# A change to a kernel

A Trainium2 kernel in raw Bass. Each change is traced through the code before it is run; then its result is given, and at the end why.

## The inputs

From the reference program:

~~~python
D_MODEL = 1024
BATCH = 1
SEQ = 256
DEPTH = 2
DEC_BATCH = 8
DEC_SEQ = 4
PAST_LEN = 1024
PAGE_SIZE = 128
N_MIXERS = 2
N_CHUNK_LAYERS = (DEPTH + 1) // 2
N_ATTN_LAYERS = DEPTH // 2
CHUNK = 128
CHUNK_WIDTH = D_MODEL
CHUNK_GROUPS = 4
CHUNK_GROUP_DIM = CHUNK_WIDTH // CHUNK_GROUPS
HEAD_DIM = 128
N_HEADS = D_MODEL // HEAD_DIM
N_KV_HEADS = N_HEADS // 2
KV_GROUP = N_HEADS // N_KV_HEADS
ROT_DIM = HEAD_DIM // 4
ROPE_THETA = 500000.0
MOBA_BLOCK = 256
MOBA_TOP_K = 3
Q_BLOCK = 8
N_EXPERT_GROUPS = 4
EXPERTS_PER_GROUP = 4
N_EXPERTS = N_EXPERT_GROUPS * EXPERTS_PER_GROUP
TOP_K_IN_GROUP = 2
D_EXPERT = D_MODEL // 4
NORM_EPS = 1e-6
NEG_INF = -1e30
kernel_name = 'hybrid_chunkmlp_moba_hmoe_step'
~~~

The reference program's inputs, by name, type and shape:

~~~text
x_prompt: float32 [1, 256, 1024]
x_sample: float32 [8, 4, 1024]
cache_k: float32 [1, 80, 128, 4, 128]
cache_v: float32 [1, 80, 128, 4, 128]
page_table: int32 [8, 8]
norm1: float32 [2, 1024]
norm2: float32 [2, 1024]
a_w_in: float32 [1, 1024, 2048]
a_g_v: float32 [1, 1024]
a_w_s: float32 [1, 4, 128, 128]
a_b_s: float32 [1, 4, 128]
a_w_out: float32 [1, 1024, 1024]
b_w_qkv: float32 [1, 1024, 2048]
b_q_norm: float32 [1, 128]
b_k_norm: float32 [1, 128]
b_w_o: float32 [1, 1024, 1024]
moe_w_group: float32 [2, 1024, 4]
moe_b_group: float32 [2, 4]
moe_w_router: float32 [2, 1024, 16]
moe_b_router: float32 [2, 16]
moe_w_gate: float32 [2, 16, 1024, 256]
moe_w_up: float32 [2, 16, 1024, 256]
moe_w_down: float32 [2, 16, 256, 1024]
~~~

## The kernel

This version passes the check below. Parts that the changes do not touch are left out, as marked.

~~~python
from contextlib import ExitStack
import concourse.bass as bass
from concourse import mybir
F32 = mybir.dt.float32
I32 = mybir.dt.int32
BF16 = mybir.dt.bfloat16
ALU = mybir.AluOpType
ACT = mybir.ActivationFunctionType
AX = mybir.AxisListType
P = 128
EPS = 1e-6
NEG = -1e30
# ... lines 13 to 22 left out
def const_columns(T, TSA, TS):
    at, out = 0, {}
    for name, n in (("ident", P), ("keep_upper", P), ("causal_neg", P), ("cos", T), ("sin", T),
                    ("rotate", ROT), ("own_causal", TSA), ("own_neg", TSA * TSA // (GRP * TS)),
                    ("earlier", 16), ("later", 16), ("spread", TSA), ("before", P), ("limits", 4),
# ... lines 28 to 35 left out
    def link(self, ins):
        self.n += 1
        ins.then_inc(self.sem, 1)
        self.eng.wait_ge(self.sem, self.base + self.n)
def hybrid_step(nc, t, o):
    D = t["x_prompt"].shape[2]
    TP = t["x_prompt"].shape[1]
    NB, TS = t["x_sample"].shape[0:2]
    TSA = NB * TS
    T = TP + TSA
    DEPTH = t["norm1"].shape[0]
    KT = D // P
# ... lines 48 to 57 left out
    QC = NH * TS
    HR = GRP * G * TS
# ... lines 60 to 64 left out
    TG = GRP * TS
    assert t["cache_k"].shape[2] == P and QC * GRP == P and DEPTH == 2 and NE == EP * EP and BLK == EP
    tok = [(c * P, P) for c in range(CH)] + [(TP, TSA)]
    cols, NCONST = const_columns(T, TSA, TS)
    with ExitStack() as ctx:
# ... lines 70 to 73 left out
        PS = ctx.enter_context(nc.psum_tensor("PS", [P, 8, 512], F32))
        half_a = sb("half_a", [P, KT * D])
        half_b = sb("half_b", [P, KT * D])
        w_a = half_a[:, :].rearrange("p (k n) -> p k n", k=KT)
        w_b = half_b[:, :].rearrange("p (k n) -> p k n", k=KT)
# ... lines 79 to 101 left out
        xT = sb("xT", [P, KT, T])
        hT = sb("hT", [P, KT, T])
        zT = sb("zT", [P, 2 * KT, T])
        tokbuf = sb("tokbuf", [P, NT, D])
        sq = sb("sq", [P, KT, T])
        cst = sb("cst", [P, NCONST])
# ... lines 108 to 112 left out
        gain_rows = sb("gain_rows", [5 * KT + 2, P])
        gains = sb("gains", [P, 5 * KT + 2])
        std = sb("std", [P, 2, T])
        rec = sb("rec", [P, 2, T])
# ... lines 117 to 119 left out
        wsS = sb("wsS", [TSA, 4, TSA])
# ... lines 121 to 161 left out
        PnT = sb("PnT", [TSA, P])
        new_part = [sb(f"new_part{g}", [P, P]) for g in range(2)]
        Sn = sb("Sn", [P, TSA])
        Pn = sb("Pn", [P, TSA])
        logitsT = std[0:R5, 1, :]
        ws_in = ws_both[:, 0, :].rearrange("p (g s) -> p g s", g=4)
        wsT = ws_both[:, 1, :].rearrange("p (g s) -> p g s", g=4)
        bs_row = shared[0:1, 0:4 * T].rearrange("p (g n) -> p g n", g=4)
        cprod = shared[0:ROT, 0:2 * T].rearrange("p (s n) -> p s n", s=2)
        sprod = shared[0:ROT, 2 * T:4 * T].rearrange("p (s n) -> p s n", s=2)
        sq_flat = sq[:, :, :].rearrange("p k n -> p (k n)")
# ... lines 173 to 177 left out
        z_all = zT[:, :, :].rearrange("p k n -> p (k n)")
        v_heads = z_all[:, (NH + KV) * T:]
# ... lines 180 to 182 left out
        z_flat = zT[:, :, :].rearrange("p k n -> p (k n)")
# ... lines 184 to 195 left out
        last_in = [x[:, 0:KT * EF].rearrange("p (k n) -> p k n", k=KT) for x in (sq_flat, hT[:, :, :].rearrange("p k n -> p (k n)"))]
        last_down = tokbuf[:, 0:FB, :]
        x_rows = [half_a[:, n_item + c * D:n_item + (c + 1) * D] for c in range(2)] + [half_b[:, n_item:n_item + D]]
        h_dram = nc.dram_tensor("h_rows", [T, D], F32, kind="Internal").ap()
        y_dram = [nc.dram_tensor(f"y_rows{l}", [T, 2, D], F32, kind="Internal").ap() for l in range(DEPTH)]
        tok_tiles = [tokbuf[:, c, :] for c in range(NT)]
        ktok = tokbuf[:, :, 0:ROWK]
        vrow = tokbuf[:, :, ROWK:2 * ROWK]
        uT, vT = zT[:, 0:KT, :], zT[:, KT:2 * KT, :]
        ident = cst[:, cols["ident"]]
        keep_upper = cst[:, cols["keep_upper"]]
        causal_neg = cst[:, cols["causal_neg"]]
        cosT = cst[0:ROT, cols["cos"]]
        sinT = cst[0:ROT, cols["sin"]]
        rotate = cst[0:ROT, cols["rotate"]]
        own_causal = cst[0:TSA, cols["own_causal"]]
        own_neg = cst[:, cols["own_neg"]]
        earlier = cst[:, cols["earlier"]]
        later = cst[:, cols["later"]]
        spread = cst[0:TS, cols["spread"]]
        before = cst[:, cols["before"]]
        limits = cst[:, cols["limits"]]
        expert_tri = cst[:, cols["expert_tri"]]
# ... lines 219 to 227 stand in the diff
            ps pneg pexp pnorm pt pt_sb po po_sb
            kt kt_dve kt_act sc sn dbias dexp dnorm dpt dpt_act dpt_dve pv pv_sb new_v o_sb ot q_set
            y_sum y_out held y_sum_pool""".split()
        S = {n: sem("s_" + n) for n in names}
        E = [{n: sem(f"e{l}_{n}") for n in """slid planned xt xt_sb gu silued hid ht ht_sb dn y_sb hot tab idx moved
              in0 in1 w0 w1 wd0 wd1 sc0 sc1""".split()} for l in range(DEPTH)]
        s_pre = [sem(f"s_pre{u}") for u in range(2)]
        s_pre_down = [sem(f"s_pre_down{u}") for u in range(2)]
        s_own, s_own_down = sem("s_own"), sem("s_own_down")
        BUFS = 5
        def weights_of(l, q):
            kind, turns = ("e1", "p0", "e0", "p1", "own")[q % BUFS], q // BUFS + 1
            over = l * (LAST // BUFS) + turns
            if kind == "own":
                return last_in, last_down, s_own, 32 * over, s_own_down, 16 * over
            u = int(kind[1])
# ... lines 244 to 258 left out
        NORMS = [(xT, 0, hT), (vT, 4 * KT, vT), (xT, 2 * KT, hT), (xT, KT, hT), (xT, 3 * KT, hT)]
        Y_ORDER = [KT - 1] + list(range(KT - 1))
        def source_ready(eng, n, k):
            if n == 0:
                eng.wait_ge(S["xt_sb"], k + 1)
            elif n == 1:
                eng.wait_ge(S["z_sb"], k + 1)
            elif n == 2:
                eng.wait_ge(S["res"], k + 1)
            elif n == 3:
                eng.wait_ge(S["added"], Y_ORDER.index(k) + 1)
            else:
                eng.wait_ge(S["res"], KT + k + 1)
# ... lines 272 to 277 left out
                eng.dma_start(page_rows(home, j).rearrange("p (a n) -> p a n", a=1),
                              src[bass.ds(page, 1)].rearrange("a p n -> p a n")).then_inc(s_home[home][part], 16)
        units = [(a, c) for a in range(KV) for c in range(CH)]
        NU = len(units)
        NHF = 2 * NB
        PARTS = 2 * GRP
        SC_BANK = (6, 2)
        def u_of(q):
            return q % 2 if isinstance(q, int) else LAST % 2
        def upto(eng, s, n):
            if not isinstance(n, int) or n > 0:
                eng.wait_ge(s, n)
        block = ctx.enter_context(nc.Block())
        @block.sync
        def _(sp):
            def load(dst, src, s):
                sp.dma_start(dst, src).then_inc(s, 16)
# ... lines 295 to 311 stand in the diff
            for b in range(NB):
                load(bs_row[:, :, TP + b * TS:TP + (b + 1) * TS], t["a_b_s"][:, :, 0:TS], S["small_in"])
            for l in range(DEPTH):
                load(w_route[:, l, :, 0:EP], t["moe_w_group"][l].rearrange("(k p) n -> p k n", p=P), S["small_in"])
                load(w_route[:, l, :, EP:R5], t["moe_w_router"][l].rearrange("(k p) n -> p k n", p=P), S["small_in"])
                load(b_route[0:EP, l:l + 1], t["moe_b_group"][l:l + 1, :].rearrange("l n -> n l"), S["small_in"])
                load(b_route[EP:R5, l:l + 1], t["moe_b_router"][l:l + 1, :].rearrange("l n -> n l"), S["small_in"])
            load(pages[:, :], t["page_table"].rearrange("b (a n) -> a (b n)", a=1), S["pages_in"])
            def expert_in(l, e, dst, s):
                for f, name in enumerate(("moe_w_gate", "moe_w_up")):
                    load(dst[f].rearrange("p (h j) n -> p h (j n)", h=2),
                         t[name][l, bass.ds(e, 1)].rearrange("a (h p j) n -> p (a h) (j n)", h=2, p=P), s)
            def expert_down(l, e, dst, s):
                load(dst.rearrange("p (a k) n -> p a (k n)", a=1),
                     t["moe_w_down"][l, bass.ds(e, 1)].rearrange("a (p k) n -> p a (k n)", p=P), s)
            def expert(l, q, wait):
                w_in, w_down, s_in, _, s_down, _ = weights_of(l, q)
# ... lines 329 to 342 left out
            def experts(l):
# ... lines 344 to 359 left out
                hold(E[l]["xt_sb"], more + NE)
                for c, (at, m) in enumerate(tok):
                    for k, dst in enumerate((tokbuf, y_second)):
                        load(dst[0:m, c, :], y_dram[l][at:at + m, k, :], s_yb[c])
# ... lines 364 to 366 left out
            load(w_a, t["a_w_out"][0].rearrange("(k p) n -> p k n", p=P), S["w_out_in"])
# ... lines 368 to 370 left out
            sp.wait_ge(S["vtok_sb"], 2 * NT)
            sp.dma_start(o["chunk"].rearrange("l b t d -> (l b t) d"), tokbuf[0:TSA, CH, :]).then_inc(S["chunk_out"], 16)
            sp.wait_ge(S["proj"], KT)
            expert(0, 1, False)
            experts(0)
            for u in range(4):
                load(w_qkv_at[u], w_qkv[:, :, u * HALF:(u + 1) * HALF], s_home[QKV_HOME[u]][0])
            sp.wait_ge(S["pages_in"], 16)
# ... lines 379 to 384 left out
            sp.wait_ge(S["vtok_sb"], 3 * NT)
            for rows, src in (("kp", ktok), ("vp", vrow)):
                sp.dma_start(o[rows].rearrange("l a (c p) h d -> p (l a c) (h d)", p=P), src[:, 0:CH, :]).then_inc(S["rows_out"], 16)
            for rows, src in (("ks", ktok), ("vs", vrow)):
                sp.dma_start(o[rows].rearrange("l b t h d -> (l b t) (h d)"), src[0:TSA, CH, :]).then_inc(S["rows_out"], 16)
# ... lines 390 to 398 left out
            for u in range(2):
                sp.wait_ge(S["pv"], 3 + u)
                load(w_o_at[u], w_o[:, :, u * HALF:(u + 1) * HALF], s_home[O_HOME[u]][0])
# ... lines 402 to 405 left out
            sp.wait_ge(S["pv"], 8)
            expert(1, 0, False)
            sp.wait_ge(S["proj"], 2 * KT)
            expert(1, 3, False)
            experts(1)
            sp.wait_ge(S["y_sum"], 1)
            sp.wait_ge(S["y_sum_pool"], 1)
            sp.dma_start(o["yp"].rearrange("a (c p) d -> p (a c) d", p=P), tokbuf[:, 0:CH, :]).then_inc(S["y_out"], 16)
            sp.wait_ge(S["y_sum"], 2)
            sp.dma_start(o["ys"].rearrange("b t d -> (b t) d"), tokbuf[0:TSA, CH, :]).then_inc(S["y_out"], 16)
            sp.wait_ge(S["y_out"], 32)
            sp.wait_ge(S["rows_out"], 64)
            sp.wait_ge(S["chunk_out"], 16)
        @block.gpsimd
        def _(pool):
            for tile, value in ((ones, 1.0), (mean_d, 1.0 / D), (mean_h, 1.0 / P), (eps, EPS)):
# ... lines 422 to 428 stand in the diff
            pool.tensor_copy(holds[:, :], cst[0:1, cols["holds"]]).then_inc(S["fill"], 1)
            def experts(l):
                def hold(s, value):
                    pool.wait_ge(s, value)
                    pool.sem_inc(S["held"], 1)
                def gather(q, r, u):
                    pool.indirect_dma_start(out=x_slots[:, u, :], out_offset=None, in_=h_dram.rearrange("t (h n) -> (t h) n", h=2),
                                            in_offset=bass.IndirectOffsetOnAxis(ap=where[:, r, 0:1], axis=0),
                                            bounds_check=2 * T - 1, oob_is_err=False).then_inc(E[l][f"in{u}"], 16)
                def scatter(q, r, u):
                    pool.indirect_dma_start(out=y_dram[l].rearrange("t k (h n) -> (t k h) n", h=2),
                                            out_offset=bass.IndirectOffsetOnAxis(ap=where[:, r, 1:2], axis=0),
                                            in_=y_slots[:, u, :], in_offset=None,
                                            bounds_check=4 * T - 1, oob_is_err=False).then_inc(E[l][f"sc{u}"], 16)
                pool.wait_ge(S["hrows_sb"], 2 * NT * (l + 1))
                pool.dma_start(h_dram[0:TP, :].rearrange("(c p) d -> p c d", p=P), tokbuf[:, 0:CH, :]).then_inc(E[l]["sc0"], 16)
                pool.dma_start(h_dram[TP:T, :], tokbuf[0:TSA, CH, :]).then_inc(E[l]["sc1"], 16)
# ... lines 446 to 450 left out
                for q in range(LAST):
                    if q + 2 <= LAST:
                        pool.wait_ge(E[l]["idx"], 2 * q + 6)
                        pool.wait_ge(E[l]["xt"], q + 1)
# ... lines 455 to 462 left out
                with pool.Fori(0, more) as i:
                    q = i + LAST
                    hold(E[l]["idx"], 2 * q + 4)
                    hold(E[l]["xt"], q + 1)
# ... lines 467 to 477 left out
            pool.wait_ge(S["pages_in"], 16)
# ... lines 479 to 481 left out
            for h in range(LH):
# ... lines 483 to 485 left out
                pool.tensor_tensor(cprod[:, h % 2, :], zT[0:ROT, h, :], cosT, ALU.mult).then_inc(S["rcos"], 1)
# ... lines 487 to 492 left out
            pool.tensor_copy(qs[:, :].rearrange("p (b h t) -> p b h t", b=NB, h=NH),
                             zT[:, 0:NH, TP:T].rearrange("p h (b t) -> p b h t", b=NB)).then_inc(S["q_set"], 1)
            for g in range(NG):
# ... lines 496 to 499 left out
                for bb in range(GRP):
                    q = qs[:, (g * GRP + bb) * QC:(g * GRP + bb + 1) * QC].rearrange("p (a r) -> p a r", a=KV)
                    pool.tensor_copy(q_pad[g][:, bb, :, bb * G * TS:(bb + 1) * G * TS], q).then_inc(S["q_set"], 1)
# ... lines 503 to 520 left out
        def _(act):
            def ready_for(func):
                act.activation(spare[:, :], eps[:, :], func)
            def squares(n):
                ready_for(ACT.Sqrt)
                for k in range(KT):
                    source_ready(act, n, k)
                    act.activation(sq[:, k, :], NORMS[n][0][:, k, :], ACT.Square).then_inc(S["squared"], 1)
            def root(n):
                act.wait_ge(S["meansq"], n + 1)
                act.activation(std[:, 0, :], PS[:, 7, 0:T], ACT.Sqrt, bias=eps[:, :]).then_inc(S["rooted"], 1)
            def route(l):
                ready_for(ACT.Exp)
# ... lines 534 to 540 left out
            def experts(l):
# ... lines 542 to 544 left out
                    act.wait_ge(el["gu"], q + 1)
                    upto(act, el["hid"], q)
                    act.activation(silu, PS[0:SLOT, 2 + u_of(q), 0:EF], ACT.Silu).then_inc(el["silued"], 1)
                def out_rows(q, free):
                    u = u_of(q)
                    act.wait_ge(el["dn"], q + 1)
                    act.wait_ge(el[f"sc{u}"], free)
                    act.copy(y_slots[:, u, :], PS[:, 5 + u, :]).then_inc(el["y_sb"], 1)
                ready_for(ACT.Silu)
                for q in range(LAST):
                    gate(q)
                    if q >= 1:
                        out_rows(q - 1, scattered(q - 3)[1])
                out_rows(LAST - 1, scattered(LAST - 3)[1])
                more = act.value_load(n_more[0:1, 0:1], min_val=1, max_val=11)
                with act.Fori(0, more) as i:
                    q = i + LAST
# ... lines 562 to 572 stand in the diff
                    root(1)
            squares(2)
            root(2)
            route(0)
            act.wait_ge(S["chunk_out"], 16)
            rows("hrows", 0, tok_tiles, "hrows_sb")
            experts(0)
            squares(3)
            root(3)
            for i in range(LH + 1):
                if i < LH:
                    act.wait_ge(S["qkv_sb"], i + 1)
                    if i >= KT:
                        act.wait_ge(S["hms"], i - KT + 1)
                    act.activation(sq[:, i % KT, :], zT[:, i, :], ACT.Square).then_inc(S["hsq"], 1)
                if i >= 1:
# ... lines 589 to 592 left out
                    act.activation(std[:, h % 2, :], PS[:, 4 + h % 2, 0:T], ACT.Sqrt, bias=eps[:, :]).then_inc(S["hroot"], 1)
# ... lines 594 to 596 left out
            def past_probs(g):
# ... lines 598 to 600 left out
                for k in range(BLK):
                    w = slice(k * MOBA_BLOCK, (k + 1) * MOBA_BLOCK)
                    act.activation(Pd[:, w], scores[:, w], ACT.Exp, bias=dst[:, g, 16 + k:17 + k], scale=SCALE,
                                   accum_out=dst[:, g, 24 + k:25 + k]).then_inc(S["dexp"], 1)
                act.activation(Pn[:, :], Sn[:, :], ACT.Exp, bias=dst[:, g, 15:16], scale=SCALE,
# ... lines 606 to 609 left out
            def past_out(g):
                act.wait_ge(S["pv"], (g + 1) * GRP)
                act.activation(o_rows[g], PS[:, SC_BANK[g], :], ACT.Identity, scale=dst[:, g, 33:34]).then_inc(S["o_sb"], 1)
            act.wait_ge(S["chunk_out"], 16)
            ready_for(ACT.Exp)
            for i in range(NHF + 2):
# ... lines 616 to 630 left out
                if 0 <= u < NU:
# ... lines 632 to 634 left out
                    for k in range(G):
                        last = act.activation(prob[:, u % 2, k * w:(k + 1) * w], PS[:, 2 + u % 2, k * w:(k + 1) * w], ACT.Exp,
                                              bias=stat[:, 1, u, k:k + 1], scale=SCALE, accum_out=stat[:, 2, u, k:k + 1])
# ... lines 638 to 646 left out
            squares(4)
# ... lines 648 to 654 left out
        def _(dve):
            chain = Chain(dve, S["dve_step"])
            def norm(n):
                src, col, dest = NORMS[n]
                dve.wait_ge(S["rooted"], n + 1)
                chain.link(dve.reciprocal(rec[:, 0, :], std[:, 0, :]))
                for k in range(KT):
                    dve.scalar_tensor_tensor(out=dest[:, k, :], in0=src[:, k, :], scalar=gains[:, col + k:col + k + 1],
                                             in1=rec[:, 0, :], op0=ALU.mult, op1=ALU.mult).then_inc(S["normed"], 1)
            def project(first):
                for ob in range(KT):
                    dve.wait_ge(S["proj"], first + ob + 1)
                    dve.tensor_tensor(xT[:, ob, :], PS[:, 4 + ob % 3, 0:T], xT[:, ob, :], ALU.add).then_inc(S["res"], 1)
            def ranks(link, values, n):
# ... lines 669 to 675 left out
                dve.tensor_tensor(cmp_ge[:, 0:n, :], cmp_ge[:, 0:n, :], earlier.unsqueeze(1).to_broadcast(bc), ALU.mult)
                link(dve.tensor_tensor(cmp_gt[:, 0:n, :], cmp_gt[:, 0:n, :], later.unsqueeze(1).to_broadcast(bc), ALU.mult))
                link(dve.tensor_tensor(cmp_ge[:, 0:n, :], cmp_ge[:, 0:n, :], cmp_gt[:, 0:n, :], ALU.add))
                link(dve.tensor_reduce(rank[:, 0:n, :], ge, AX.X, ALU.add))
            def route(l):
                link = chain.link
                dve.wait_ge(S["logits"], l + 1)
                dve.tensor_scalar(logitsT, PS[0:R5, 6, 0:T], b_route[:, l:l + 1], None, ALU.add).then_inc(S["biased"], 1)
# ... lines 684 to 687 left out
                link(dve.tensor_copy(lg[0:TSA, full:NR, :], pl[0:TSA, full:NR, :]))
# ... lines 689 to 693 left out
                link(dve.scalar_tensor_tensor(out=wsel[:, :, :], in0=rank[:, :, :], scalar=2.0, in1=ex[:, :, :],
                                              op0=ALU.is_lt, op1=ALU.mult))
                dve.tensor_reduce(s_two[:, :], wsel[:, :, :], AX.X, ALU.add)
                link(dve.tensor_reduce(s_all[:, :], ex[:, :, :], AX.X, ALU.add))
                dve.reciprocal(s_two[:, :], s_two[:, :])
                link(dve.reciprocal(s_all[:, :], s_all[:, :]))
# ... lines 700 to 703 left out
                link(dve.scalar_tensor_tensor(out=fac[:, :, :], in0=rank5[:, :, 0, :], scalar=1.0, in1=two5[:, :, 1:5],
                                              op0=ALU.is_lt, op1=ALU.mult))
                link(dve.tensor_tensor(fac[:, :, :], fac[:, :, :], all5[:, :, 0:1].to_broadcast([P, NT, EP]), ALU.mult))
                four = [P, NT, EP, EP]
                link(dve.tensor_tensor(gates[:, :, :].rearrange("p c (r n) -> p c r n", n=EP), wsel5[:, :, 1:5, :],
                                       fac[:, :, :].unsqueeze(3).to_broadcast(four), ALU.mult))
                link(dve.tensor_scalar(group_on[:, :, :], rank5[:, :, 0, :], 1.0, None, ALU.is_lt))
                for k in range(2):
                    last = dve.scalar_tensor_tensor(out=chosen[:, :, k, :].rearrange("p c (r n) -> p c r n", n=EP),
                                                    in0=rank5[:, :, 1:5, :], scalar=float(k),
                                                    in1=group_on[:, :, :].unsqueeze(3).to_broadcast(four),
                                                    op0=ALU.is_equal, op1=ALU.mult)
                link(last)
                dve.tensor_tensor(chosen_any[:, :, :], chosen[:, :, 0, :], chosen[:, :, 1, :], ALU.add).then_inc(S["picked"], 1)
                dve.wait_ge(S["fill"], 11)
                two = [P, NT, 2, NE]
                link(dve.tensor_tensor(pick[:, :, :, :], chosen[:, :, :, :], gates[:, :, :].unsqueeze(2).to_broadcast(two), ALU.mult))
# ... lines 721 to 731 left out
                link(dve.tensor_tensor(tri[:, :].rearrange("p (a b) -> p a b", a=NE), extra[:, :].unsqueeze(1).to_broadcast([P, NE, NE]),
                                       expert_tri.rearrange("p (a b) -> p a b", a=NE), ALU.mult))
                link(dve.tensor_reduce(extra_at[:, :], tri[:, :].rearrange("p (a b) -> p a b", a=NE), AX.X, ALU.add))
                link(dve.scalar_tensor_tensor(out=extra_off[:, :], in0=extra_at[:, :], scalar=float(SLOT), in1=extra_slot,
                                              op0=ALU.mult, op1=ALU.add))
# ... lines 737 to 741 left out
                link(dve.tensor_tensor(past_slot[:, :, :], past_slot[:, :, :], extra_off[:, :].unsqueeze(1).to_broadcast(three), ALU.mult))
                link(dve.tensor_tensor(place[:, :, :], place[:, :, :], past_slot[:, :, :], ALU.add))
                link(dve.tensor_tensor(pick[:, :, :, :], chosen[:, :, :, :], place[:, :, :].unsqueeze(2).to_broadcast(two), ALU.mult))
# ... lines 745 to 756 left out
            def plan(l):
                link = chain.link
                link(dve.tensor_tensor(extra_at[:, :], extra_at[:, :], extra[:, :], ALU.add))
                link(dve.tensor_tensor(late[:, :, :], extra_at[0:1, :].unsqueeze(1).to_broadcast([1, 10, NE]),
                                       cst[0:1, cols["extra_items"]].unsqueeze(2).to_broadcast([1, 10, NE]), ALU.is_le))
# ... lines 762 to 765 left out
            def experts(l):
                el = E[l]
                def x_tile(q, free):
                    u = u_of(q)
                    dve.wait_ge(el["xt"], q + 1)
                    upto(dve, el["gu"], free)
                    dve.tensor_copy(x_slotsT[:, u], PS[:, u, :].rearrange("p (j h n) -> p j h n", j=4, h=2)).then_inc(el["xt_sb"], 1)
                def gated(q, r):
                    dve.wait_ge(el["silued"], q + 1)
                    upto(dve, el["ht"], q)
                    dve.scalar_tensor_tensor(out=hid, in0=PS[SLOT:2 * SLOT, 2 + u_of(q), 0:EF], scalar=found[0:SLOT, r, 2:3],
                                             in1=silu, op0=ALU.mult, op1=ALU.mult).then_inc(el["hid"], 1)
# ... lines 778 to 787 left out
                for q in range(LAST):
                    if q >= 1:
                        gated_up(q - 1)
                    gated(q, q % RING)
# ... lines 792 to 805 left out
                with dve.Fori(0, n) as i:
                    q = i + LAST
                    dve.wait_ge(el["slid"], i + 1)
                    one_hot(l, q + 2)
                    dve.wait_ge(el["hot"], q + 3)
                    dve.tensor_scalar(slots[:, :, :], slots[:, :, :], -float(SLOT), None, ALU.add).then_inc(el["slid"], 1)
                    indices(l, q + 2, 1)
                    gated(q, LAST % RING)
                    gated_up(q)
                    x_tile(q + 1, q + 1)
                    dve.wait_ge(el["sc1"], more_scattered(i))
                    dve.wait_ge(el["idx"], 2 * q + 6)
                    dve.tensor_copy(found[:, LAST % RING, :], found[:, 0, :])
                    dve.tensor_copy(where[:, LAST % RING, :], where[:, 0, :]).then_inc(el["moved"], 1)
                    dve.wait_ge(el["moved"], 2 * i + 2)
                    dve.tensor_copy(found[:, 0, :], found[:, 1, :])
                    dve.tensor_copy(where[:, 0, :], where[:, 1, :]).then_inc(el["moved"], 1)
                    dve.wait_ge(el["moved"], 2 * i + 3)
            dve.wait_ge(S["prep"], 1)
            dve.tensor_copy(gains[:, :], PS[:, 6, 0:5 * KT + 2]).then_inc(S["prep_sb"], 1)
# ... lines 826 to 842 stand in the diff
                dve.tensor_copy(tokbuf[0:n, i // 2, (i % 2) * 512:(i % 2 + 1) * 512], PS[0:n, 4 + i % 2, :]).then_inc(S["vtok_sb"], 1)
            dve.wait_ge(S["z_sb"], 2 * KT)
            for j in range(KT):
                dve.wait_ge(S["mixed"], j + 1)
                dve.tensor_tensor(uT[:, j, :], PS[:, j % 4, 0:T], uT[:, j, :], ALU.mult).then_inc(S["gated"], 1)
            project(0)
            dve.wait_ge(S["res"], KT)
            norm(2)
            route(0)
            experts(0)
            for c, (_, m) in enumerate(tok):
                dve.wait_ge(s_yb[c], 2 * 16)
                dve.tensor_tensor(tokbuf[0:m, c, :], tokbuf[0:m, c, :], y_second[0:m, c, :], ALU.add).then_inc(S["yt"], 1)
            for i, k in enumerate(Y_ORDER):
                dve.wait_ge(S["hrows_t"], i + 1)
                dve.tensor_tensor(xT[:, k, :], PS[:, k, 0:T], xT[:, k, :], ALU.add).then_inc(S["added"], 1)
            dve.wait_ge(S["added"], KT)
            norm(3)
            for i in range(2 * KT + 1):
                if i < 2 * KT:
                    dve.wait_ge(S["qkv"], i + 1)
                    dve.tensor_copy(zT[:, i, :], PS[:, i % 4, 0:T]).then_inc(S["qkv_sb"], 1)
                h = i - 2
                if 0 <= h < LH:
                    col = 5 * KT + h // NH
                    dve.wait_ge(S["hroot"], h + 1)
                    dve.reciprocal(rec[:, h % 2, :], std[:, h % 2, :]).then_inc(S["hrec"], 1)
                    dve.wait_ge(S["hrec"], h + 1)
                    dve.wait_ge(S["hsq"], h + 1)
                    dve.scalar_tensor_tensor(out=zT[:, h, :], in0=zT[:, h, :], scalar=gains[:, col:col + 1],
                                             in1=rec[:, h % 2, :], op0=ALU.mult, op1=ALU.mult).then_inc(S["hnormed"], 1)
                h = i - 4
                if 0 <= h < LH:
                    dve.wait_ge(S["rot"], h + 1)
                    dve.tensor_tensor(sprod[:, h % 2, :], PS[0:ROT, 6 + h % 2, 0:T], sinT, ALU.mult).then_inc(S["rsin"], 1)
                    dve.wait_ge(S["rsin"], h + 1)
                    dve.wait_ge(S["rcos"], h + 1)
                    dve.tensor_tensor(zT[0:ROT, h, :], cprod[:, h % 2, :], sprod[:, h % 2, :], ALU.add).then_inc(S["roped"], 1)
            link = chain.link
# ... lines 882 to 889 left out
            def past_bias(g):
                ranks(link, dst[:, g, 0:4].unsqueeze(1), 1)
                link(dve.tensor_scalar(dst[:, g, 8:12], rank[:, 0, :], TOP_BLOCKS - 0.5, NEG, ALU.is_gt, ALU.mult))
# ... lines 893 to 895 left out
                link(dve.tensor_tensor(Sn[:, :], PS[:, (5, 7)[g], 256:256 + TSA], own_neg[:, g * TSA:(g + 1) * TSA], ALU.add))
# ... lines 897 to 899 left out
                link(dve.tensor_scalar(dst[:, g, 15:16], dst[:, g, 14:15], -SCALE, None, ALU.mult))
                dve.tensor_scalar(dst[:, g, 16:20], dst[:, g, 8:12], SCALE, dst[:, g, 15:16], ALU.mult, ALU.add).then_inc(S["dbias"], 1)
            def past_sums(g):
                dve.wait_ge(S["dexp"], (g + 1) * (BLK + 1))
                link(dve.tensor_reduce(dst[:, g, 32:33], dst[:, g, 24:29], AX.X, ALU.add))
                link(dve.reciprocal(dst[:, g, 33:34], dst[:, g, 32:33]))
                dve.tensor_scalar(Pn[:, :], Pn[:, :], dst[:, g, 33:34], None, ALU.mult).then_inc(S["dnorm"], 1)
            def past_probs_up(g):
# ... lines 908 to 910 left out
                dve.tensor_copy(PnT[:, :], PS[0:TSA, (7, 3)[g], 0:P]).then_inc(S["dpt_dve"], 1)
# ... lines 912 to 914 left out
            def past_rows(g):
                dve.wait_ge(S["ot"], g + 1)
                for bb in range(GRP):
                    past = PS[:, 4 + g, bb * P:(bb + 1) * P].rearrange("p (a b g t) -> p b a g t", a=KV, b=GRP, g=G)[:, bb]
                    new = new_part[g][:, :].rearrange("p (a b g t) -> p b a g t", a=KV, b=GRP, g=G)[:, bb]
                    at = TP + g * TG + bb * TS
                    dve.tensor_tensor(hT[:, :, at:at + TS].rearrange("p (a g) t -> p a g t", a=KV), past, new,
                                      ALU.add).then_inc(S["pv_sb"], 1)
            for i in range(NHF + 2):
                if i < NHF:
                    key_page(4 * i)
                if i == 0:
                    for c, (_, n) in enumerate(tok):
                        dve.wait_ge(S["kvt"], NT + c + 1)
                        dve.tensor_copy(ktok[0:n, c, :], PS[0:n, 2 + (NT + c) % 4, :]).then_inc(S["vtok_sb"], 1)
                u = i - 1
                if 0 <= u < NU:
# ... lines 932 to 937 left out
                    dve.tensor_scalar(stat[:, 1, u, :], stat[:, 0, u, :], -SCALE, None, ALU.mult).then_inc(S["pneg"], 1)
# ... lines 939 to 942 left out
                if 0 <= u < NU:
                    rows2 = prob[:, u % 2, 0:G * w].rearrange("p (g n) -> p g n", g=G)
                    dve.wait_ge(S["pexp"], u + 1)
                    link(dve.reciprocal(stat[:, 3, u, :], stat[:, 2, u, :]))
                    dve.tensor_tensor(rows2, rows2, stat[:, 3, u, :].unsqueeze(2).to_broadcast([P, G, w]), ALU.mult).then_inc(S["pnorm"], 1)
                u = i - 2
                if 0 <= u < NU:
                    a, c = units[u]
                    dve.wait_ge(S["po"], u + 1)
                    dve.tensor_copy(hT[:, G * a:G * (a + 1), c * P:(c + 1) * P],
# ... lines 953 to 972 left out
            dve.wait_ge(S["res"], 2 * KT)
            norm(4)
# ... lines 975 to 977 left out
            for c, (_, m) in ((0, tok[0]), (CH, tok[CH])):
                dve.wait_ge(s_yb[c], 4 * 16)
                chain.link(dve.tensor_tensor(tokbuf[0:m, c, :], tokbuf[0:m, c, :], y_second[0:m, c, :], ALU.add))
                dve.tensor_tensor(tokbuf[0:m, c, :], tokbuf[0:m, c, :], x_rows[c][0:m, :], ALU.add).then_inc(S["y_sum"], 1)
        @block.tensor
        def _(pe):
            def mean_squares(n, which=range(KT)):
                for k in which:
                    pe.wait_ge(S["squared"], n * KT + k + 1)
                    mm = pe.matmul(PS[:, 7, 0:T], mean_d[:, :], sq[:, k, :], start=(k == 0), stop=(k == KT - 1))
                    if k == KT - 1:
                        mm.then_inc(S["meansq"], 1)
            def tiles(bank, w, col, src, s, ready=None):
                for k in range(KT):
                    if ready is not None:
                        pe.wait_ge(*ready(k))
                    mm = pe.matmul(PS[:, bank, 0:T], w[:, k, col:col + P], src[:, k, :], start=(k == 0), stop=(k == KT - 1))
                mm.then_inc(s, 1)
            def project(first, weights, src, n, ready=None):
                for ob in range(KT):
                    if ob >= 3:
                        pe.wait_ge(S["res"], first + ob - 2)
                    tiles(4 + ob % 3, *weights(ob), src, S["proj"], ready if ob == 0 else None)
                    if ob >= 3:
                        mean_squares(n, [ob - 3])
                mean_squares(n, range(KT - 3, KT))
            def route(l):
                for k in range(KT):
                    pe.wait_ge(S["normed"], (2, 4)[l] * KT + k + 1)
                    mm = pe.matmul(PS[0:R5, 6, 0:T], w_route[:, l, k, :], hT[:, k, :], start=(k == 0), stop=(k == KT - 1))
                mm.then_inc(S["logits"], 1)
                pe.wait_ge(S["biased"], l + 1)
                for c, (at, n) in enumerate(tok):
                    mm = pe.transpose(PS[0:n, 5, c * R5:(c + 1) * R5], logitsT[:, at:at + n], ident[0:R5, 0:R5])
                mm.then_inc(S["logits_up"], 1)
                rows(hT, "hrows", "hrows_sb", 2 * NT * l)
# ... lines 1014 to 1023 left out
            def rows(src, s, taken, base):
                for i in range(2 * NT):
# ... lines 1026 to 1028 left out
                    for j in range(4):
                        mm = pe.transpose(PS[0:n, i % 4, j * P:(j + 1) * P], src[:, (i % 2) * 4 + j, at:at + n], ident)
                    mm.then_inc(S[s], 1)
            def experts(l):
# ... lines 1033 to 1041 left out
                def rows_up(q, came, free):
                    u = u_of(q)
                    pe.wait_ge(el[f"in{u}"], came)
                    upto(pe, el["xt_sb"], free)
                    for j in range(4):
                        mm = pe.transpose(PS[:, u, j * P:(j + 1) * P], x_slots[:, u, bass.ds(j, P, 4)], ident)
                    mm.then_inc(el["xt"], 1)
                def gate_up(q, w_in, s, landed_in, free):
                    u = u_of(q)
                    pe.wait_ge(s, landed_in)
                    pe.wait_ge(el["xt_sb"], q + 1)
# ... lines 1053 to 1058 left out
                def gated_up(q):
# ... lines 1060 to 1063 left out
                    for f in range(FB):
                        mm = pe.transpose(PS[:, 4, f * SLOT:(f + 1) * SLOT], hid[:, bass.ds(f, P, FB)], ident[0:SLOT, 0:SLOT])
# ... lines 1066 to 1086 left out
                    gate_up(q, *tiles_in(q), q - 1)
                    if q >= 1:
                        gated_up(q - 1)
                    if q + 3 <= LAST + 1:
                        table_of(q + 3)
                    rows_up(q + 1, gathered(q + 1)[1], q)
                    if q >= 1:
                        down(q - 1, *tiles_down(q - 1), q - 2)
                gated_up(LAST - 1)
                down(LAST - 1, *tiles_down(LAST - 1), LAST - 2)
                pe.wait_ge(el["planned"], 1)
                more = pe.value_load(n_more[0:1, 0:1], min_val=1, max_val=11)
                with pe.Fori(0, more) as i:
                    q = i + LAST
                    gate_up(q, [ew_in[1][:, f] for f in range(2)], el["w1"], 32 * i + 32 * (LAST // BUFS + 1), q)
                    table_of(q + 2)
# ... lines 1103 to 1134 stand in the diff
            pe.wait_ge(S["prep_sb"], 3)
            for i in range(2 * NT):
                at, n = tok[i // 2]
                if i >= 2:
                    pe.wait_ge(S["vtok_sb"], i - 1)
                for j in range(4):
                    mm = pe.transpose(PS[0:n, 4 + i % 2, j * P:(j + 1) * P], vT[:, (i % 2) * 4 + j, at:at + n], ident)
                mm.then_inc(S["vtok"], 1)
            pe.wait_ge(S["small_in"], 16 * (CH + NB + 4 * DEPTH))
            pe.wait_ge(S["z_sb"], 2 * KT)
            pe.wait_ge(S["vtok_sb"], 2 * NT)
            for j in range(KT):
                q = j // (KT // 4)
                if j >= 4:
                    pe.wait_ge(S["gated"], j - 3)
                pe.matmul(PS[:, j % 4, 0:T], ones[0:1, :], bs_row[:, q, :], start=True, stop=True)
                for c, (at, n) in enumerate(tok):
                    w = wsT[:, q, :] if c < CH else wsS[:, q, :]
                    mm = pe.matmul(PS[:, j % 4, at:at + n], tokbuf[0:n, c, j * P:(j + 1) * P], w,
                                   start=False, stop=True, skip_group_check=True)
                mm.then_inc(S["mixed"], 1)
            pe.wait_ge(S["w_out_in"], 16)
            project(0, lambda ob: (w_a, ob * P), uT, 2, lambda k: (S["gated"], k + 1))
            route(0)
            experts(0)
            for c, (at, n) in enumerate(tok):
                pe.wait_ge(S["yt"], c + 1)
                for k in Y_ORDER:
                    mm = pe.transpose(PS[:, k, at:at + n], tokbuf[0:n, c, k * P:(k + 1) * P], ident[0:n, 0:n])
                    if c == CH:
                        mm.then_inc(S["hrows_t"], 1)
            mean_squares(3)
            for i in range(2 * KT):
# ... lines 1168 to 1171 left out
                tiles(i % 4, w_qkv_at[i // 4], (i % 4) * P, hT, S["qkv"],
                      (lambda k: (S["normed"], 3 * KT + k + 1)) if i == 0 else None)
                h = i - 1
                if 0 <= h < LH:
# ... lines 1176 to 1178 left out
                    pe.matmul(PS[:, 4 + h % 2, 0:T], mean_h[:, :], sq[:, h % KT, :], start=True, stop=True).then_inc(S["hms"], 1)
                h = i - 3
                if 0 <= h < LH:
# ... lines 1182 to 1184 left out
                    pe.matmul(PS[0:ROT, 6 + h % 2, 0:T], rotate, zT[0:ROT, h, :], start=True, stop=True).then_inc(S["rot"], 1)
            def key_page(n):
# ... lines 1187 to 1191 left out
                for a in range(KV):
                    mm = pe.transpose(PS[:, n % 2, a * P:(a + 1) * P], page[:, a * P:(a + 1) * P], ident)
# ... lines 1194 to 1210 left out
            def new_scores(g):
                for a in range(KV):
                    mm = pe.matmul(PS[a * HR:(a + 1) * HR, (5, 7)[g], 256:256 + TSA], q_all[:, g, a, :], zT[:, NH + a, TP:T],
                                   start=True, stop=True)
                mm.then_inc(S["sn"], 1)
            def past_probs_up(g):
# ... lines 1217 to 1222 left out
                for j in range(NPAGE):
                    pe.transpose(PS[:, (4, 0)[g] + j // 4, (j % 4) * P:(j % 4 + 1) * P], Pd[:, j * P:(j + 1) * P], ident)
                pe.transpose(PS[0:TSA, (7, 3)[g], 0:P], Pn[:, :], ident).then_inc(S["dpt"], 1)
            def new_values(g):
# ... lines 1227 to 1229 left out
                for a in range(KV):
                    mm = pe.matmul(PS[:, (7, 3)[g], P + a * HR:P + (a + 1) * HR], vrow[0:TSA, CH, a * P:(a + 1) * P],
# ... lines 1232 to 1245 left out
            def past_rows(g):
# ... lines 1247 to 1249 left out
                for bb in range(GRP):
                    mm = pe.transpose(PS[:, 4 + g, bb * P:(bb + 1) * P], o_rows[g][:, bb * P:(bb + 1) * P], ident)
                mm.then_inc(S["ot"], 1)
            pe.wait_ge(S["qkv_sb"], 2 * KT - 2)
            for i in range(NHF + 2):
# ... lines 1255 to 1257 left out
                if i == 0:
                    pe.wait_ge(S["qkv_sb"], 2 * KT)
                    for n_row in range(2 * NT):
# ... lines 1261 to 1265 left out
                        for a in range(KV):
                            mm = pe.transpose(PS[0:n, 2 + n_row % 4, a * P:(a + 1) * P],
                                              zT[:, NH + (KV if n_row < NT else 0) + a, at:at + n], ident)
                        mm.then_inc(S["kvt"], 1)
                u = i - 1
                if 0 <= u < NU:
                    a, c = units[u]
                    w = (c + 1) * P
                    if u < 2:
                        pe.wait_ge(S["kvt_sb"], NT)
                        pe.wait_ge(S["vtok_sb"], 3 * NT)
                    upto(pe, S["pexp"], u - 1)
                    for k in range(G):
                        mm = pe.matmul(PS[:, 2 + u % 2, k * w:(k + 1) * w], zT[:, G * a + k, c * P:w], zT[:, NH + a, 0:w],
# ... lines 1280 to 1285 left out
                if 0 <= u < NU:
# ... lines 1287 to 1290 left out
                    for k in range(c + 1):
                        for h in range(G):
                            mm = pe.transpose(PS[:, 4, (G * k + h) * P:(G * k + h + 1) * P], prob[:, u % 2, h * w + k * P:h * w + (k + 1) * P], ident)
# ... lines 1294 to 1325 left out
            project(KT, lambda ob: (w_o_at[ob // 4], (ob % 4) * P), hT, 4)
            route(1)
            pe.wait_ge(S["hrows_sb"], 4 * NT)
            rows(xT, "xrows", "xrows_sb", 0)
            pe.wait_ge(S["xrows_sb"], 2 * NT)
            experts(1)
INPUTS = ["x_prompt", "x_sample", "cache_k", "cache_v", "page_table", "norm1", "norm2", "a_w_in", "a_g_v", "a_w_s",
          "a_b_s", "a_w_out", "b_w_qkv", "b_q_norm", "b_k_norm", "b_w_o", "moe_w_group", "moe_b_group",
          "moe_w_router", "moe_b_router", "moe_w_gate", "moe_w_up", "moe_w_down"]
def constants(TP, NB, TS, past):
    import numpy as np
    TSA = NB * TS
    T = TP + TSA
    cols, n = const_columns(T, TSA, TS)
    c = np.zeros((P, n), np.float32)
    row, col = np.arange(P)[:, None], np.arange(P)[None, :]
    c[:, cols["ident"]] = row == col
# ... lines 1343 to 1345 left out
    pos = np.concatenate([np.arange(TP), np.tile(past + np.arange(TS), NB)]).astype(np.float32)
# ... lines 1347 to 1355 left out
    r, q = np.arange(TSA)[:, None], np.arange(TSA)[None, :]
    c[0:TSA, cols["own_causal"]] = (r // TS == q // TS) & (r <= q)
    masks = []
    for g in range(NB // GRP):
        b, s = GRP * g + row // (G * TS) % GRP, row % TS
        masks.append(np.where((q // TS == b) & (q % TS <= s), 0.0, NEG))
# ... lines 1362 to 1365 left out
    c[0:TS, cols["spread"]] = np.arange(TS)[:, None] == q % TS
# ... lines 1367 to 1388 left out
def kernel(**inputs):
# ... lines 1390 to 1396 left out
    _, TP, D = inputs["x_prompt"].shape
    NB, TS, _ = inputs["x_sample"].shape
    past = inputs["page_table"].shape[1] * inputs["cache_k"].shape[2]
    arrays["in_consts"] = constants(TP, NB, TS, past)
    for name in INPUTS + ["consts"]:
        a = arrays[f"in_{name}"]
        t[name] = nc.dram_tensor(f"in_{name}", a.shape, mybir.dt.from_np(a.dtype), kind="ExternalInput").ap()
    shapes = {"yp": (1, TP, D), "ys": (NB, TS, D), "kp": (1, 1, TP, KV, P), "vp": (1, 1, TP, KV, P),
              "ks": (1, NB, TS, KV, P), "vs": (1, NB, TS, KV, P), "chunk": (1, NB, TS, D)}
# ... lines 1406 to 1409 left out
~~~

## The check

Each version is built for the chip and then run in the instruction-level simulator with its race detector on. The run must end, and the outputs must be finite and agree with the reference within bounds. A version can fail by a data race, a semaphore race, a deadlock, NaN or inf, wrong values, a read of memory that it has not written, or a refusal by the build. The simulator fills memory that was never written with NaN and refuses most reads of bytes that still belong to an earlier tile. The race detector takes semaphore waits and drains, with what follows from them, as order. Queue order serves between TensorE's matmuls and transposes, except in the row-tile case below; on another engine it does not order a compute instruction's write after an earlier compute instruction's read, whatever the distance. It also counts as data races, when nothing orders them, two engines on one PSUM bank and 32-partition quadrant, reads included; two matmuls from different row tiles of one tiling mode into one bank and quadrant; and two Pool instructions in which different Q7 cores both read or both write the same 16 partitions, the cores being counted from each operand's start partition. A wait on an engine's compute instruction covers its earlier compute instructions. Most reads of SBUF or PSUM bytes last written under another tensor's name are refused, padding included.

## Change 1, to the kernel above

~~~diff
--- before.py
+++ after.py
@@ -219,9 +219,9 @@
         expert_slot = cst[:, cols["expert_slot"]]
         extra_slot = cst[:, cols["extra_slot"]]
         halves = cst[:, cols["halves"]]
-        names = """x_in w_v_in const_in small_in gains_in pages_in w_u_in w_out_in
+        names = """ident_in x_in w_v_in const_in small_in gains_in pages_in w_u_in w_out_in
             fill prep prep_sb xt xt_sb squared meansq rooted normed
-            z z_sb vtok vtok_sb mixed gated proj res chunk_out
+            z z_row z_sb vtok vtok_sb mixed gated proj res chunk_out
             logits biased logits_up shifted exped picked counted hrows hrows_sb ysum yt added dve_step
             xrows xrows_sb hrows_t
             qkv qkv_sb hsq hms hroot hrec hnormed rot rcos rsin roped kvt kvt_sb rows_out
@@ -295,17 +295,18 @@
             def hold(s, value):
                 sp.wait_ge(s, value)
                 sp.sem_inc(S["held"], 1)
+            load(ident, t["consts"][:, cols["ident"]], S["ident_in"])
             load(tokbuf[:, 0:CH, :], t["x_prompt"].rearrange("a (c p) d -> p (a c) d", p=P), S["x_in"])
             load(tokbuf[0:TSA, CH, :], t["x_sample"].rearrange("b t d -> (b t) d"), S["x_in"])
-            load(cst[:, :], t["consts"], S["const_in"])
             load(gain_rows[0:2 * KT, :], t["norm1"].rearrange("l (k p) -> (l k) p", p=P), S["gains_in"])
             load(gain_rows[2 * KT:4 * KT, :], t["norm2"].rearrange("l (k p) -> (l k) p", p=P), S["gains_in"])
             load(gain_rows[4 * KT:5 * KT, :], t["a_g_v"].rearrange("l (k p) -> (l k) p", p=P), S["gains_in"])
             load(gain_rows[5 * KT:5 * KT + 1, :], t["b_q_norm"], S["gains_in"])
             load(gain_rows[5 * KT + 1:5 * KT + 2, :], t["b_k_norm"], S["gains_in"])
-            load(ws_in, t["a_w_s"].rearrange("l g t s -> t (l g) s"), S["gains_in"])
             w_in = t["a_w_in"][0].rearrange("(k p) n -> p k n", p=P)
             load(w_a, w_in[:, :, D:2 * D], S["w_v_in"])
+            load(cst[:, P:], t["consts"][:, P:], S["const_in"])
+            load(ws_in, t["a_w_s"].rearrange("l g t s -> t (l g) s"), S["const_in"])
             load(w_b, w_in[:, :, 0:D], S["w_u_in"])
             for c in range(CH):
                 load(bs_row[:, :, c * P:(c + 1) * P], t["a_b_s"], S["small_in"])
@@ -422,7 +423,7 @@
                 pool.memset(tile[:, :], value).then_inc(S["fill"], 1)
             for tile in (lg, place, past_slot):
                 pool.memset(tile[:, :, :], 0.0).then_inc(S["fill"], 1)
-            pool.wait_ge(S["const_in"], 16)
+            pool.wait_ge(S["const_in"], 32)
             pool.tensor_copy(lanes[:, :], cst[:, cols["lanes"]]).then_inc(S["fill"], 1)
             pool.tensor_copy(marks[:, :, :, 0:6], cst[:, cols["marks"]].rearrange("p (c k n) -> p c k n", c=NT, k=2)).then_inc(S["fill"], 1)
             pool.tensor_copy(items[:, 0:NE], cst[0:1, cols["first_items"]]).then_inc(S["fill"], 1)
@@ -562,11 +563,17 @@
                     gate(q)
                     out_rows(q, 16 * i + scattered(LAST - 2)[1])
             act.wait_ge(S["fill"], 5)
-            squares(0)
+            ready_for(ACT.Sqrt)
+            act.wait_ge(S["prep_sb"], 1)
+            for k in range(KT):
+                act.wait_ge(S["xt"], k + 1)
+                act.activation(hT[:, k, :], PS[:, k % 4, 0:T], ACT.Identity, scale=gains[:, k:k + 1]).then_inc(S["normed"], 1)
+                act.wait_ge(S["xt_sb"], k + 1)
+                act.activation(sq[:, k, :], xT[:, k, :], ACT.Square).then_inc(S["squared"], 1)
             root(0)
             for j in range(2 * KT):
-                act.wait_ge(S["z"], j + 1)
-                act.activation(zT[:, (j + KT) % (2 * KT), :], PS[:, j % 4, 0:T], ACT.Gelu_apprx_tanh).then_inc(S["z_sb"], 1)
+                act.wait_ge(S["z_row"], j + 1)
+                act.activation(zT[:, (j + KT) % (2 * KT), :], zT[:, (j + KT) % (2 * KT), :], ACT.Gelu_apprx_tanh).then_inc(S["z_sb"], 1)
                 if j == KT - 1:
                     squares(1)
                 if j == KT + 1:
@@ -826,17 +833,26 @@
             for k in range(KT):
                 dve.wait_ge(S["xt"], k + 1)
                 dve.tensor_copy(xT[:, k, :], PS[:, k % 4, 0:T]).then_inc(S["xt_sb"], 1)
+            def z_rows(j):
+                dve.wait_ge(S["z"], j + 1)
+                dve.tensor_tensor(zT[:, (j + KT) % (2 * KT), :], PS[:, j % 4, 0:T], rec[:, 0, :], ALU.mult).then_inc(S["z_row"], 1)
+            dve.wait_ge(S["rooted"], 1)
+            chain.link(dve.reciprocal(rec[:, 0, :], std[:, 0, :]))
+            z_rows(0)
             dve.wait_ge(S["prep"], 2)
             dve.tensor_tensor(wsT, PS[:, 5, :].rearrange("p (g s) -> p g s", g=4),
                               keep_upper.unsqueeze(1).to_broadcast([P, 4, P]), ALU.mult).then_inc(S["prep_sb"], 1)
-            dve.wait_ge(S["prep_sb"], 1)
-            norm(0)
+            z_rows(1)
             dve.wait_ge(S["prep"], 3)
             corner = PS[0:TSA, 6, 0:4 * TS].rearrange("p (g t) -> p g t", g=4).unsqueeze(2).to_broadcast([TSA, 4, NB, TS])
             dve.tensor_tensor(wsS[:, :, :].rearrange("p g (b t) -> p g b t", b=NB), corner,
                               own_causal.rearrange("p (b t) -> p b t", b=NB).unsqueeze(1).to_broadcast([TSA, 4, NB, TS]),
                               ALU.mult).then_inc(S["prep_sb"], 1)
+            for j in range(2, KT + 4):
+                z_rows(j)
             norm(1)
+            for j in range(KT + 4, 2 * KT):
+                z_rows(j)
             for i in range(2 * NT):
                 _, n = tok[i // 2]
                 dve.wait_ge(S["vtok"], i + 1)
@@ -1103,32 +1119,41 @@
                     gated_up(q)
                     down(q, ew_down[1], el["wd1"], 16 * i + 16 * (LAST // BUFS + 1), q)
                     rows_up(q + 1, 16 * i + gathered(LAST + 2)[1], q + 1)
-            pe.wait_ge(S["const_in"], 16)
+            pe.wait_ge(S["ident_in"], 16)
+            pe.wait_ge(S["gains_in"], 16 * 5)
+            pe.transpose(PS[:, 6, 0:5 * KT + 2], gain_rows[:, :], ident[0:5 * KT + 2, 0:5 * KT + 2]).then_inc(S["prep"], 1)
             pe.wait_ge(S["x_in"], 32)
             for k in range(KT):
                 if k >= 4:
                     pe.wait_ge(S["xt_sb"], k - 3)
+                    pe.wait_ge(S["normed"], k - 3)
                 for c, (at, n) in enumerate(tok):
                     mm = pe.transpose(PS[:, k % 4, at:at + n], tokbuf[0:n, c, k * P:(k + 1) * P], ident[0:n, 0:n])
                 mm.then_inc(S["xt"], 1)
                 if k == 0:
-                    pe.wait_ge(S["gains_in"], 16 * 6)
-                    pe.transpose(PS[:, 6, 0:5 * KT + 2], gain_rows[:, :], ident[0:5 * KT + 2, 0:5 * KT + 2]).then_inc(S["prep"], 1)
-            for j in range(4):
-                mm = pe.transpose(PS[:, 5, j * P:(j + 1) * P], ws_in[:, j, :], ident)
-            mm.then_inc(S["prep"], 1)
-            pe.wait_ge(S["fill"], 5)
-            mean_squares(0)
-            pe.wait_ge(S["prep_sb"], 2)
-            pe.matmul(PS[0:TSA, 6, 0:4 * TS], spread, wsT[0:TS, :, 0:TS], start=True, stop=True).then_inc(S["prep"], 1)
+                    pe.wait_ge(S["fill"], 5)
+                if k >= 2:
+                    mean_squares(0, [k - 2])
+            mean_squares(0, range(KT - 2, KT))
             for j in range(2 * KT):
                 if j == 0:
                     pe.wait_ge(S["w_v_in"], 16)
                 if j == KT:
                     pe.wait_ge(S["w_u_in"], 16)
-                pe.wait_ge(S["z_sb"], j - 3) if j >= 4 else pe.wait_ge(S["xt_sb"], KT)
-                tiles(j % 4, w_a if j < KT else w_b, (j % KT) * P, hT, S["z"],
-                      (lambda k: (S["normed"], k + 1)) if j == 0 else None)
+                if j >= 4:
+                    pe.wait_ge(S["z_row"], j - 3)
+                else:
+                    pe.wait_ge(S["xt_sb"], KT)
+                    pe.wait_ge(S["normed"], KT)
+                tiles(j % 4, w_a if j < KT else w_b, (j % KT) * P, hT, S["z"])
+                if j == 0:
+                    pe.wait_ge(S["const_in"], 32)
+                    for g in range(4):
+                        mm = pe.transpose(PS[:, 5, g * P:(g + 1) * P], ws_in[:, g, :], ident)
+                    mm.then_inc(S["prep"], 1)
+                if j == 1:
+                    pe.wait_ge(S["prep_sb"], 2)
+                    pe.matmul(PS[0:TSA, 6, 0:4 * TS], spread, wsT[0:TS, :, 0:TS], start=True, stop=True).then_inc(S["prep"], 1)
                 if j == KT + 1:
                     mean_squares(1)
             pe.wait_ge(S["normed"], 2 * KT)
~~~

### Trace

Step 1. Hunks in the diff's order.
- Names: adds semaphores `ident_in` and `z_row`.
- sync: the identity columns of `cst` load first on `ident_in`; the rest, `cst[:, P:]`, loads later on `const_in`, as does `ws_in`, so `const_in` totals 32 and `gains_in` totals 80.
- gpsimd: the wait on `const_in` rises from 16 to 32.
- scalar: `squares(0)` becomes a loop that writes hT from PSUM banks `k % 4` scaled by `gains`, then squares xT. Gelu now reads zT in place after `z_row`.
- vector: `norm(0)` goes. `z_rows(j)` multiplies bank `j % 4` by `rec[:, 0, :]` into zT. `norm(1)` stands between `z_rows(11)` and `z_rows(12)`.
- tensor: the gains transpose comes first (bank 6). Mean squares (bank 7) interleave with the x transposes (banks 0 to 3). The `ws_in` transposes (bank 5) follow the j = 0 tiles, and the corner matmul (bank 6) follows j = 1.

Sizes: KT = 8, T = 256 + 32 = 288, CH = 2, NT = 3.

Step 2. Load counts. `gains_in` receives norm1, norm2, a_g_v, b_q_norm and b_k_norm, so 5 × 16 = 80, and PE waits for `16 * 5`. `const_in` receives two loads, and both printed waiters ask for 32. The full totals are used, so the partial-increment hazard of two DMAs on one semaphore does not arise. The ident columns are written under `cst`, the name they are read by. The load `cst[:, P:]` is complementary if `ident` starts at column 0, which its first place in `const_columns` with width P indicates. DVE reads `keep_upper` and `own_causal` after `prep` 2 and `prep` 3, and PE signals both after `const_in` 32. The loads hold.

Step 3. Does the start deadlock? PE transposes gains (`prep` = 1), and DVE copies them (`prep_sb` = 1). PE does x tile 0 (`xt` = 1), then waits for `fill` 5, which the pool memsets give before the pool's `const_in` wait. At k = 2, PE runs `mean_squares(0, [0])`, which waits for `squared` 1. ACT has `fill` 5, `prep_sb` 1 and `xt` 1, makes `normed` 1, gets `xt_sb` 1 from DVE, and gives `squared` 1. At k = 4, PE waits for `xt_sb` 1 and `normed` 1. At k = 7 it waits for `xt_sb` 4 and `normed` 4, both reachable. The last `mean_squares` gives `meansq` 1, then ACT's `root(0)` gives `rooted` 1. No cycle appears here.

Step 4. Who reads the x banks, and in what order? For k = 0, PE writes `PS[:, 0, 0:288]` and raises `xt` to 1. DVE runs

`dve.wait_ge(S["xt"], k + 1)` then `dve.tensor_copy(xT[:, k, :], PS[:, k % 4, 0:T])`.

ACT runs

`act.wait_ge(S["xt"], k + 1)` then `act.activation(hT[:, k, :], PS[:, k % 4, 0:T], ACT.Identity, scale=gains[:, k:k + 1])`.

Both are released by the same value of `xt`. Does any other wait separate them? ACT's `act.wait_ge(S["xt_sb"], k + 1)` stands after its PSUM read, so it orders only the square. At k, ACT has seen `xt_sb` k from the previous trip, which covers DVE's copy of tile k − 1 and not that of tile k. ACT's `prep_sb` 1 covers only the gains copy, which precedes the loop. DVE never waits for `normed` in this loop.

DVE's copy of bank 0 and ACT's read of bank 0, both on all four quadrants, are therefore unordered at k = 0. The same holds for bank 3 at k = 3 and for bank 3 again at k = 7. The Trainium skill's PSUM page says that ScalarE-read with VectorE-read on one bank and quadrant raises a collision, and the check counts reads. This is a data race, and it arises from the semaphore structure alone. Before the change ACT read only xT, after `xt_sb`, so no such pair existed.

Step 5. Is the reuse of these banks by PE ordered? At k = 4, PE waits for both `xt_sb` 1 and `normed` 1, so both readers of bank 0 are finished. Before the z tiles, PE waits for `xt_sb` 8 and `normed` 8. PE against the readers is closed by those four lines; only the reader against reader remains.

Step 6. The z path. Tiles j = 0 write bank 0 and give `z` 1. DVE has `rooted` 1 and a linked reciprocal, and `z_rows(0)` gives `z_row` 1. PE waits for `const_in` 32 and transposes ws into bank 5 (`prep` 2), runs j = 1 (`z` 2), and waits for `prep_sb` 2, which DVE gives after `z_rows(0)` without needing `z` 2. `z_rows(1)` then takes `z` 2, and `prep` 3 follows. At j = 4, PE waits for `z_row` 1. At j = 9, PE runs `mean_squares(1)`, which needs `squared` 16; ACT gives this at its j = 7 after `z_sb` 8. DVE's `z_rows(11)` needs `z` 12, and PE reaches j = 11 after that, with `z_row` 8 given. ACT's `root(1)` at j = 9 needs `meansq` 2. No deadlock is found. Bank 6 for the corner is written after `prep_sb` 2, later than the gains copy. Each operand is legal: one PSUM input for DVE, and a `[P, 1]` scale for ACT.

Step 7. What does `rec[:, 0, :]` hold for the last four tiles? `z_rows` reads `rec[:, 0, :]`, meant to be the reciprocal root of x. `norm(1)` begins `chain.link(dve.reciprocal(rec[:, 0, :], std[:, 0, :]))` after `rooted` 2, so it replaces that row by the reciprocal root of v. Then `for j in range(KT + 4, 2 * KT): z_rows(j)` multiplies j = 12 to 15 (zT rows 4 to 7, half of u) by v's factor. That gives finite wrong values in every run that goes so far.

Step 8. Is that overwrite ordered after the earlier reads? `rooted` 2 comes from ACT, which by its j = 9 has waited for `z_row` 10, that is for `z_rows(0)` to `z_rows(9)`. The reads of `rec[:, 0, :]` in `z_rows(10)` and `z_rows(11)` have no wait before the reciprocal writes the row. Queue order on DVE does not order a write after an earlier read for the detector, so a second data race lies here.

Step 9. Other places. The in-place Gelu waits for `z_row` j + 1, which closes its read of zT. `squares(1)` overwrites sq after `meansq` 1, because `root(0)` waited for it, so PE's reads are done.

Step 10. Ranking. The ACT and DVE reads of bank 0 at k = 0 come first, are unordered in the code itself, and precede everything else found. The write of `rec` over pending reads is a later race, and the wrong scaling of half of u would show only at the outputs. The forecast is a data race by a PSUM bank conflict in the x transposes.

Verdict before the run: it fails with a data race (chance of passing: 3 in 100).

### Result

The version failed with a data race.

~~~text
PsumBankConflict: PSUM bank conflict (core 0): Activation READ(PS) and the earlier DVE READ(PS) both use PSUM bank 0, partitions 0-31, and nothing orders them: the earlier instruction is DVE instruction #2 and engine Activation is only synchronized with DVE instructions through #1.
Prior Instruction I-3331 : DVE TensorCopy wait:S[s_xt]>=1 out=[dt.float32@xT_set:[[2304, 128], [1, 288]]] in=[dt.float32@PS_set:[[4096, 128], [1, 288]]]  update:S[s_xt_sb]++1
Current Instruction I-2692 : ACT Activation wait:S[s_xt]>=1 out=[dt.float32@hT_set:[[2304, 128], [1, 288]]] in=[dt.float32@PS_set:[[4096, 128], [1, 288]], 0, dt.float32@gains_set:[[42, 128], [1, 1]], 0] func=ActivationFunctionType.Identity  update:S[s_normed]++1
~~~

## Trying a fix

Step 4 found this: DVE instruction #2 is the `xT` copy of `PS` bank 0 and the Activation writes `hT`; both wait only for `s_xt` >= 1. Steps 7 and 8 found the later slip on `rec[:, 0, :]`. ACT needs `xt_sb` before its read, and `z_rows` needs its own row.

~~~diff
--- before.py
+++ after.py
@@ -567,7 +567,6 @@
             act.wait_ge(S["prep_sb"], 1)
             for k in range(KT):
-                act.wait_ge(S["xt"], k + 1)
+                act.wait_ge(S["xt_sb"], k + 1)
                 act.activation(hT[:, k, :], PS[:, k % 4, 0:T], ACT.Identity, scale=gains[:, k:k + 1]).then_inc(S["normed"], 1)
-                act.wait_ge(S["xt_sb"], k + 1)
                 act.activation(sq[:, k, :], xT[:, k, :], ACT.Square).then_inc(S["squared"], 1)
             root(0)
@@ -836,7 +835,7 @@
             def z_rows(j):
                 dve.wait_ge(S["z"], j + 1)
-                dve.tensor_tensor(zT[:, (j + KT) % (2 * KT), :], PS[:, j % 4, 0:T], rec[:, 0, :], ALU.mult).then_inc(S["z_row"], 1)
+                dve.tensor_tensor(zT[:, (j + KT) % (2 * KT), :], PS[:, j % 4, 0:T], rec[:, 1, :], ALU.mult).then_inc(S["z_row"], 1)
             dve.wait_ge(S["rooted"], 1)
-            chain.link(dve.reciprocal(rec[:, 0, :], std[:, 0, :]))
+            chain.link(dve.reciprocal(rec[:, 1, :], std[:, 0, :]))
             z_rows(0)
             dve.wait_ge(S["prep"], 2)
~~~

`xt_sb` k + 1 puts DVE's copy before ACT's read of the same bank, and PE already waits for both readers. Row 1 of `rec` keeps x's factor through `z_rows(15)`, while `norm(1)` writes row 0. No count changes, and DVE's copies never wait for ACT directly. The head norms overwrite row 1 only much later. The remaining risk is a left-out waiter on `const_in`, `gains_in` or `prep`, or a left-out alias of `rec`. Chance of passing: 84 in 100.

The patched version passed the check.

The pass agrees with both repairs: ACT's read of a bank after DVE's copy, and x's factor kept in row 1 of `rec` past `norm(1)`. The patch cures both faults. It gives up only ACT's bank read beside DVE's copy of the same tile. The `rec` edits were not tested alone, and the patched version was not run on a chip. The forecast's guesses about left-out waiters and aliases met no contradiction.

## Why change 1 failed

The deciding rule, from the check and the Trainium skill's PSUM page, is that two engines on one bank and quadrant conflict, reads included. Before the change DVE alone read the x tiles in these banks; `squares(0)` read `xT` after `xt_sb`. A chip would be exposed: the page reports overlapping ScalarE and VectorE reads raising `PSUM_COLLISION`, with mostly wrong data. This kernel was not run on one.

The trace in hindsight. The forecast was right. Step 4 decided it: it named the engine pair, bank 0 and the wait that comes too late. Step 2 took the place of `ident` at column 0 from the order of names, with the rest of `const_columns` left out; the results do not contradict it. Steps 7 and 8 named further faults in `rec[:, 0, :]`, in the scaling of j = 12 to 15 and in the write over the reads of `z_rows(10)` and `z_rows(11)`. The first run stopped earlier, so neither was shown. The patched version has neither, since `z_rows` there reads `rec[:, 1, :]`, which `norm(1)` does not write; no run tested them apart from the bank fault.

To carry over. When a change gives a PSUM bank a second reader on another engine, and both readers touch the same quadrant, look for waits, direct or through other engines, that order one read after the other; two waits on the same producer value alone leave ScalarE and VectorE free to collide.
